# A change to a kernel

A Trainium2 kernel in raw Bass. Each change is traced through the code before it is run; then its result is given, and at the end why.

## The inputs

From the reference program:

~~~python
D_MODEL = 1024
BATCH = 1
SEQ = 512
DEPTH = 2
N_MIXERS = 2
N_LAYERS_A = (DEPTH + 1) // 2
N_LAYERS_B = DEPTH // 2
EPS = 1e-6
N_MOD = 6
MLA_HEADS = 16
Q_LORA = 512
KV_LORA = 256
QK_NOPE = 64
QK_ROPE = 32
V_HEAD = 64
ROPE_THETA = 10000.0
Q_BLOCK = 128
MASK_VALUE = -1e30
GDN_HEADS = 8
GDN_DK = 128
GDN_DV = 128
CONV_K = 4
CHUNK = 64
D_FF = 2816
N_EXPERTS = 8
TOP_K = 2
D_FF_EXPERT = 1408
MLA_IN = Q_LORA + KV_LORA + QK_ROPE
GDN_QKV = 2 * GDN_HEADS * GDN_DK + GDN_HEADS * GDN_DV
GDN_IN = GDN_QKV + GDN_HEADS * GDN_DV + 2 * GDN_HEADS
DEPTH_2 = 1
HEAD_DIM = 64
N_BRANCHES = 4
BRANCH_WIDTH = 256
RWKV_HEADS = 4
RWKV_WIDTH = RWKV_HEADS * HEAD_DIM
RWKV_DECAY_RANK = 64
RWKV_ICL_RANK = 64
RWKV_GATE_RANK = 128
RWKV_DECAY_SCALE = 0.606531
RWKV_LN_EPS = 64e-5
RWKV_COLS = 3 * RWKV_WIDTH + RWKV_DECAY_RANK + RWKV_ICL_RANK + RWKV_GATE_RANK
DIL_PATTERNS = ((128, 1), (512, 4), (2048, 16))
DIL_GROUPS = 3
DIL_HEADS_PER_GROUP = 4
DIL_QKV = DIL_HEADS * HEAD_DIM
def setup_inputs(seed=0):
    out = dict(first_inputs(seed))
    for name, value in second_inputs(seed + 1).items():
        if name != "x":
            out[name + "_2"] = value
    return out
def setup_inputs(seed=0):
    import zlib
    import numpy as np
    out = dict(_drawn_inputs(seed))
    spreads = {}
    factors = {'mla_q_norm': 6.69}
    for name, (base, spread) in spreads.items():
        noise = np.random.default_rng([zlib.crc32(name.encode()), seed]).standard_normal(out[name].shape)
        drawn = base * np.exp(spread * noise) if base else spread * noise
        out[name] = __import__('jax').numpy.asarray(drawn.astype(out[name].dtype))
    for name, factor in factors.items():
        out[name] = (out[name] * factor).astype(out[name].dtype)
    return out
~~~

## The kernel

This version passes the check below. Parts that the changes do not touch are left out, as marked.

~~~python
import math
from contextlib import ExitStack
import numpy as np
import concourse.bass as bass
from concourse import mybir
F32 = mybir.dt.float32
F32R = mybir.dt.float32r
I32 = mybir.dt.int32
ALU = mybir.AluOpType
ACT = mybir.ActivationFunctionType
AX = mybir.AxisListType.X
S = 512
P = 128
NEG = -1e30
FE = 1408
# ... lines 16 to 20 left out
def pieces(K, M, wide=2):
    out, off = [], 0
    KB, MB = K // P, M // P
# ... lines 24 to 26 left out
        step = -(-KB // -(-KB // most))
# ... lines 28 to 35 left out
    for _, k0, kc, m0, mw in pieces(K, M, wide):
# ... lines 37 to 53 left out
    sl = slopes(12).reshape(3, 4)
    for g, (win, d) in enumerate(DIL):
        ok = (rel >= 0) & (rel % d == 0) & (rel <= win)
# ... lines 57 to 64 left out
    half = 16
# ... lines 66 to 140 left out
        sl = slice(e * FE, (e + 1) * FE)
# ... lines 142 to 160 left out
        sl = slice(e * FE, (e + 1) * FE)
        w[f"gu2_{e}"] = interleave(g2[:, sl], u2[:, sl])
        w[f"dn2_{e}"] = d2[sl]
    ada = f("ada_w")
# ... lines 165 to 187 left out
MUL, ADD, SUB, MAX, MIN = ALU.mult, ALU.add, ALU.subtract, ALU.max, ALU.min
# ... lines 189 to 191 left out
    cond = [("ada0", n, True) for n in range(24)] + [("ada1", n, True) for n in range(24)]
    def w(name, ids):
        out.extend((name, n, False) for n in ids)
    def c(n):
        for _ in range(n):
            out.append(cond.pop(0))
# ... lines 198 to 249 left out
class Sem:
    def __init__(self, nc, name, known, core):
        self.h, self.name, self.core = nc.alloc_semaphore("s_" + name), name, core
        self.n, self.at, self.known, self.joined = 0, {}, known.get(name), 0
    def up(self, *events, by=1):
        self.n += by
        for e in events:
            self.at[(self.core.side, e) if self.core.side else e] = self.n
        return self.h, by
    def find(self, event):
        keys = [(self.core.side, event), event] if self.core.side else [event]
# ... lines 261 to 272 left out
    def has(self, event):
        return self.find(event) is not None
    def now(self):
        return self, self.n
class Seq:
    def __init__(self, eng):
        self.do, self.seen = eng, {}
    def wait_ge(self, *marks):
        for sem, value in marks:
            if value > self.seen.get(sem.name, 0):
                self.do.wait_ge(sem.h, value)
                self.seen[sem.name] = value
def tt(e, out, x, y, op):
    return e.do.tensor_tensor(out, x, y, op)
def ts(e, out, x, c0, c1, *ops):
    return e.do.tensor_scalar(out, x, c0, c1, *ops)
def stt(e, out, x, c, y, op0, op1):
    return e.do.scalar_tensor_tensor(out, x, c, y, op0, op1)
def act(e, out, x, f, **kw):
    return e.do.activation(out, x, f, **kw)
def free(use):
    return "free", use
# ... lines 295 to 297 left out
    def __init__(self, key, src, n, rs, gain, shift, dst, ring, src_ok, rs_ok, gain_ok=(), dst_ok=(), ring_ok=()):
        self.key, self.src, self.n, self.rs, self.gain, self.shift, self.dst, self.ring = key, src, n, rs, gain, shift, dst, ring
        self.src_ok, self.rs_ok, self.gain_ok, self.dst_ok, self.ring_ok = src_ok, rs_ok, gain_ok, dst_ok, ring_ok
class Core:
    def __init__(self, nc, d, items=None, stop=99):
        self.nc, self.d, self.stop = nc, d, stop
        self.known = items or {}
# ... lines 305 to 307 left out
        self.P, self.A, self.V, self.G = (self.sem(n) for n in ("matmuls", "scalar", "vector", "pool"))
        self.L = [self.sem(f"load{i}") for i in range(NST)]
# ... lines 310 to 321 left out
        self.use = {}
# ... lines 323 to 329 left out
    def at(self, name, shape, tile, dt=F32):
        return self.nc.alloc_sbuf_tensor_at(name, shape, dt, offset=BASE_SBUF + -(-int(tile * TILE) // 32) * 32)
    def memory(self):
        nc = self.nc
        self.ps = [nc.psum_tensor(f"ps{i}", [P, 512], F32).__enter__() for i in range(8)]
# ... lines 335 to 338 left out
        self.prm_all, self.cst_all = small[:, 0:n], small[:, n:n + cw]
# ... lines 340 to 342 left out
        self.cond = small[:, o + 160:o + 168]
# ... lines 344 to 360 left out
        self.sq = self.at("sq", [P, 512], 44)[:, :]
        part = self.at("part", [P, 2, 256], 45)
        self.part = [part[:, i, :] for i in range(2)]
    def c(self, n):
        return self.cst[n]
    def take(self, use, at=None):
# ... lines 367 to 369 left out
        before, self.prev[at], self.use[self.side, use] = self.prev[at], use, at
# ... lines 371 to 373 left out
    def bank(self, use):
        at = self.side, use
        return self.ps[self.use.get(at, self.known.get("use", {}).get(at, 0))]
# ... lines 377 to 379 left out
        name, n, _ = self.list[i]
        _, k0, kc, m0, mw = self.parts[name][n]
        return k0, kc, m0, mw
    def sync_load(self, upto):
        s = self.s
# ... lines 385 to 391 stand in the diff
            off, _, kc, _, mw = self.parts[name][n]
            w = kc * mw * P
            if k is not None:
                s.wait_ge(self.used(k))
            elif i >= FIRST and self.opens[self.slot[i]] == "gu0_0":
                s.wait_ge(self.P(("wo", 0)))
            if name[:3] in ("gu1", "dn1"):
                src = self.d[name[:3]].rearrange("(e f) -> e f", e=8)[bass.DynSlice(self.expert[int(name[4:])], 1), off:off + P * w]
                src = src.rearrange("e (p n) -> (e p) n", p=P)
            else:
                src = self.d[name][off:off + P * w].rearrange("(p n) -> p n", p=P)
            s.do.dma_start(self.stage(i)[:, 0:w], src).then_inc(*self.load(i).up(i, by=16))
# ... lines 404 to 406 left out
        for i, (name, n, _) in enumerate(self.list):
# ... lines 408 to 425 left out
    def load(self, i):
        return (self.L + self.E + self.M)[self.slot[i]]
# ... lines 428 to 434 stand in the diff
        return i, self.stage(i)[:, 0:kc * mw * P].rearrange("p (k m) -> p k m", k=kc)
    def after(self, i):
        return next((j for j in range(i + 1, min(i + NST, len(self.list))) if not self.list[j][2]), None)
    def cut(self, i, half):
        _, kc, _, mw = self.size(i)
        k = (0, (kc + 1) // 2, kc)
        return slice(k[half] * mw * P, k[half + 1] * mw * P), self.rank[i] % 2
    def act_split(self, j, half):
        a = self.a
        c, b = self.cut(j, half)
        a.wait_ge(self.load(j)(j))
# ... lines 446 to 458 left out
    def act_ahead(self, name, n, more=True, halves=4):
        for j, half in list(self.due("a", name, n, more))[:halves]:
            self.made["a"].add((j, half))
            self.act_split(j, half)
    def dve_ahead(self, name, n, more=True, halves=4):
        for j, half in list(self.due("v", name, n, more))[:halves]:
            self.made["v"].add((j, half))
            self.dve_split(j, half)
    def halved(self, i):
        _, kc, _, mw = self.size(i)
# ... lines 469 to 475 stand in the diff
        got, ids = {}, list(ids)
        for first in [ids[0:lead]] + [[n] for n in ids[lead:]]:
            todo = []
            for n in first:
                i = self.place[name, n]
                k0, kc, m0, mw = self.size(i)
                if k0 == 0:
                    got.update({m0 + m: self.take((key, m0 + m), at[m]) for m in range(mw)})
                todo += [(n, i, m, kk) for m in range(mw) for kk in range(kc)]
            if first == ids[0:lead]:
                todo.sort(key=lambda o: (0, o[3]) if o[3] < 3 else (o[1], o[3]))
            for step, (n, i, m, kk) in enumerate(todo):
                k0, kc, m0, mw = self.size(i)
                hi, lo, wt = self.halved(i)
                q, (ps, vacant) = k0 + kk, got[m0 + m]
# ... lines 491 to 496 stand in the diff
                z = self.mm(ps[:, :], wb, Xh[:, q, :], False, q == KB - 1)
                if kk == kc - 1:
                    last = not any(o[0] == n for o in todo[step + 1:])
                    z.then_inc(*self.P.up(*([(key, m0 + m)] if q == KB - 1 else []), *([("w", i)] if last else [])))
                yield
    def pe_gemm_tok(self, key, name, ids, X, ok):
        p = self.p
        Xh, Xl = X
        for n in ids:
            i = self.place[name, n]
            _, kc, _, mw = self.size(i)
            hi, lo, wt = self.halved(i)
# ... lines 509 to 518 left out
    def mm(self, out, lhsT, rhs, start=True, stop=True):
        return self.p.do.matmul(out, lhsT, rhs, start=start, stop=stop, skip_group_check=True)
# ... lines 521 to 524 left out
    def dve_ada(self, i, n):
        v, V = self.v, self.V
        k, w = self.raw(f"ada{i}", n)
        r = self.ada_sum(i, n)
        v.wait_ge(self.load(k)(k), self.A("cond"))
        if (i, n) not in self.early:
            v.wait_ge(self.P(("ada", i, n - 2) if n > 1 else ("ada", 0, 22 + n)))
        ts(v, r, w[:, 0, :], self.cond[:, 0:1], None, MUL).then_inc(*V.up())
        for kk in range(1, 8):
            if kk % 2 == 0:
                yield
# ... lines 536 to 541 stand in the diff
            _, vacant = self.take(use, at=6 if (i, c) == (0, 1) else 7)
            self.p.wait_ge(*vacant)
        return self.bank(use)
    def pe_ada(self, i, n):
        p = self.p
# ... lines 547 to 553 stand in the diff
    def pe_ada_raw(self, i, n):
        p = self.p
        c, o = n // 4, n % 4
        ps = self.mod_bank(i, c)
        k, w = self.raw(f"ada{i}", n)
        p.wait_ge(self.load(k)(k), self.A("cond"))
# ... lines 560 to 562 left out
        z.then_inc(*self.P.up(("w", k), ("ada", i, n)))
    def dve_mod(self, i, c, n=None):
        v, cols = self.v, slice(8 * c, 8 * c + 8)
        for o in range(4):
            v.wait_ge(self.P(("ada", i, 4 * c + o)))
        use = ("mod", i, c)
        tt(v, self.mod[i][:, cols], self.bank(use)[:, 0:8], self.prm[f"ab{i}"][:, cols], ADD).then_inc(*self.V.up(use, free(use)))
    def dve_gain(self, key, i, which, norm):
        v = self.v
        o = (i * 2 + (which > 0)) * 8
        dst = self.col[:, o:o + 8]
        v.wait_ge(self.V(("mod", i, which)), self.V(("mod", i, which + 1)))
        stt(v, dst, self.mod[i][:, 8 * which + 8:8 * which + 16], 1.0, self.prm[norm], ADD, MUL).then_inc(*self.V.up((key, "gain")))
# ... lines 576 to 583 left out
    def act_rstd(self, use, D, eps, dst, event, *marks, bias=None):
        a, A = self.a, self.A
        a.wait_ge(self.P(use), *marks)
        act(a, dst, self.bank(use)[:, :], ACT.Ln, bias=self.c(eps), scale=1.0 / D).then_inc(*A.up(free(use)))
# ... lines 588 to 597 stand in the diff
            z = self.mm(ps[:, :], ones, more[0], False, True)
        z.then_inc(*self.P.up(use))
    def ring_of(self, N, m):
        return N.ring[m % len(N.ring)], ([self.V((N.key, "l", m - len(N.ring)))] if m >= len(N.ring) else list(N.ring_ok))
    def dve_norm(self, N, after=None):
        v, V = self.v, self.V
# ... lines 604 to 614 left out
        for m in range(N.n):
            r, ok = self.ring_of(N, m)
# ... lines 617 to 621 left out
    def act_norm(self, N, after=None):
        a, A = self.a, self.A
# ... lines 624 to 640 left out
    def normed(self, key):
        return lambda q: [self.V((key, "l", q))]
# ... lines 643 to 648 left out
    def dve_add(self, key, m, src, g, mark, done=(), i=0, which=0):
        v, V = self.v, self.V
# ... lines 651 to 653 left out
        v, V = self.v, self.V
# ... lines 655 to 658 left out
    def act_square(self, key, m, ring, scale, *marks):
        a = self.a
        dst = ring[m % len(ring)] if m else self.sq
# ... lines 662 to 665 left out
class Mla:
    def mla(self):
        L = Space()
        L.X = tuple(self.at(n, [P, 8, 512], o, F32R) for n, o in (("xhi", 46), ("xlo", 54)))
        L.XK = tuple(t[:, 4:6, :] for t in L.X)
        L.V = self.at("mlav", [P, 4, 8, 192], 62)
        ot = self.at("mlao", [P, 4, 512], 74)
        early = [self.at(n, [P, 2, 512], o) for n, o in (("mlaoa", 52), ("mlaob", 60))]
        L.OT = [early[i % 2][:, i // 2, :] for i in range(4)] + [ot[:, i, :] for i in range(4)]
        low = self.at("mlaraw", [P, 4, 512], 84)
        L.raw = [low[:, i, :] for i in range(4)] + [ot[:, i, :] for i in range(4)]
        L.cs = self.at("rope", [P, 2, 512], 78)
        L.q = [self.at("mlaq", [96, 4, 512], 80)[:, i, :] for i in range(1)]
        q, k = self.at("mlaqh", [96, 4, 512], 80), self.at("mlakh", [96, 4, 512], 84)
        L.q, L.k = [q[:, i, :] for i in range(4)], [k[:, i, :] for i in range(4)]
        L.kr, L.tab = self.at("krope", [96, 512], 88)[:, :], self.at("tab", [P, 512], 89)[:, :]
        t, b, pt = self.at("tmp", [P, 4, 512], 90), self.at("prob", [P, 5, 512], 94), self.at("probt", [P, 4, 512], 99)
        L.tmp, L.sl, L.pt = [t[:, i, :] for i in range(4)], [b[:, i, :] for i in range(5)], [pt[:, i, :] for i in range(4)]
        L.rs, L.rq = L.sl[0], L.pt[0]
        L.XE = tuple(self.at(n, [P, 2, 512], o, F32R) for n, o in (("xkhi", 95), ("xklo", 97)))
        L.cols = [self.spare[:, 8 * i:8 * i + 8] for i in range(6)]
        L.scale = 96.0 ** -0.5
# ... lines 688 to 690 left out
        L.raw_ok = lambda m: self.V(("win", "raw", m))
        L.n1 = Norm("n1", lambda m: self.x[:, m, :], 8, L.rs, self.gain(0, 0), self.mod[0][:, 0:8], L.X, L.tmp,
                    lambda m: [self.Dx("x")], [self.A("rs1")], [self.V(("n1", "gain"))],
                    (), [self.P(("sqx", 7))])
        L.nq = Norm("nq", lambda m: L.raw[m], 4, L.rq, self.prm["qn"], None, L.X, L.tmp,
                    lambda m: [L.raw_ok(m)], [self.A("rsq")], (), [self.P(("win", 6))], [self.V("krope"), self.P("sumq")])
        L.nk = Norm("nk", lambda m: L.raw[4 + m], 2, L.rs, self.prm["kvn"], None, L.XE, [L.raw[6], L.raw[7]],
                    lambda m: [L.raw_ok(4 + m)], [self.A("rsk")])
# ... lines 699 to 701 left out
        self.mla_dve(L)
        self.mla_pool(L)
# ... lines 704 to 712 stand in the diff
        p.wait_ge(self.Dh[2]("constants head"))
        self.pe_ada(0, 0)
        self.pe_ada_raw(0, 2)
        self.pe_ada(0, 1)
        ps, vacant = self.take("sqx")
        for m in range(8):
            p.wait_ge(A(("sqx", m)), *vacant)
            self.mm(ps[:, :], self.c("ones"), L.tmp[2 + m % 2], m == 0, m == 7).then_inc(*P_.up(("sqx", m), *(["sqx"] if m == 7 else [])))
        for n in (3, 4, 5, 6, 7):
            (self.pe_ada_raw if n == 5 else self.pe_ada)(0, n)
        for step, _ in enumerate(self.pe_gemm("win", "win", (2, 0, 1, 3), L.X, self.normed("n1"))):
# ... lines 724 to 728 left out
        for _ in self.mla_project(L, 0):
            pass
        self.banks(range(3))
        units = self.mla_units()
        more = None
        def scores(n):
# ... lines 735 to 737 left out
            p.wait_ge(*vacant, A(("qe", h)), V(("qe", h)), A(("ke", h)), V("turned"))
            self.mm(ps[:, 0:w], L.q[k][:, i * P:(i + 1) * P], L.k[k][:, 0:w]).then_inc(*P_.up(("s", n)))
        def turn(n):
            w = (units[n][1] + 1) * P
            ps, vacant = self.take(("t", n))
            p.wait_ge(*vacant, A(("e", n)))
            for c in range(0, w, P):
                z = self.tr(ps[:, c:c + P], L.sl[n % 5][:, c:c + P])
# ... lines 746 to 752 stand in the diff
            p.wait_ge(A(free(("t", n))), A(("v", h // 4, 3)), self.G("ones"))
# ... lines 754 to 776 stand in the diff
        (c0, c1), (h0, h1), (k0, k1) = self.heads
        n, w = self.prm_all.shape[1], self.cst_all.shape[1]
        a.do.dma_start(self.prm_all[:, c0:c1], self.d["prm"][:, c0:c1]).then_inc(*self.Dh[0].up("c", by=16))
        a.do.dma_start(self.x[:, :, :], self.d["x"].rearrange("(p k n) -> p k n", p=P, k=8)).then_inc(*self.Dx.up("x", by=16))
        a.do.dma_start(self.cst_all[:, 0:k1 - n], self.d["cst"][:, 0:k1 - n]).then_inc(*self.Dh[2].up("constants head", by=16))
        a.do.dma_start(self.prm_all[:, h0:h1], self.d["prm"][:, h0:h1]).then_inc(*self.Dh[1].up("params head", by=16))
        a.wait_ge(self.Dh[0]("c"))
        act(a, self.cond, self.prm["c"], ACT.Silu).then_inc(*A.up("cond"))
# ... lines 785 to 797 left out
        for pos, n in enumerate((2, 0, 1, 3)):
# ... lines 799 to 807 left out
            if pos == 1:
                a.wait_ge(V("angles"))
                act(a, L.cs[:, :, :], L.cs[:, :, :], ACT.Sin).then_inc(*A.up("sin"))
# ... lines 811 to 814 left out
        def heads(n):
            self.act_ahead("wv", n)
            for t in range(4):
                use = ("wv", n, t)
                a.wait_ge(P_(use))
                dst = L.V[:, t, 2 * n:2 * n + 2, :].rearrange("p g (s c) -> p g s c", c=64)[:, :, 0:3:2, :]
                act(a, dst, self.bank(use)[:, 0:256].rearrange("p (g s c) -> p g s c", g=2, s=2), ACT.Copy).then_inc(*A.up(free(use), ("v", n, t)))
        self.act_ahead("wv", 0)
# ... lines 823 to 842 stand in the diff
            a.wait_ge(P_(("o", 4 * h + 3)), *([V(("od", h - 2))] if h > 1 else [V(("nq", "l", 3))]))
            act(a, r, self.bank(("oh", h))[low, :], ACT.Ln).then_inc(*A.up())
            a.wait_ge(A.now())
# ... lines 846 to 854 stand in the diff
            if 3 <= n < 67:
                u = n - 3
                w = (units[u][1] + 1) * P
# ... lines 858 to 861 left out
            if n < 64:
# ... lines 863 to 880 stand in the diff
                self.act_ahead("wo", 0, n == 63)
        self.across_act(L, 7)
        for n in range(4):
            self.act_ahead("wo", n)
            for m in (2 * n, 2 * n + 1):
                self.act_square("wo", m, L.tmp[0:2], 1.0, *([V("posread")] if m == 0 else []))
        self.last_square = L.tmp[1], A(("wo", "q", 7))
    def across_act(self, L, m):
        marks = [self.V(("od", 2 * m)), self.V(("od", 2 * m + 1)), self.P((("k", 7), 0))]
        if m > 5:
            marks.append(self.V(("ot", "l", m - 6)))
        self.act_high("ot", L.X, m, L.OT[m], *marks)
    def mla_pool(self, L):
# ... lines 894 to 899 stand in the diff
        v.wait_ge(self.Do("pos"))
        v.do.tensor_copy(ang, self.sq.bitcast(I32)).then_inc(*V.up("posread"))
        v.wait_ge(V.now())
        ts(v, ang, ang, self.c("inv"), None, MUL).then_inc(*V.up())
        v.wait_ge(V.now())
        ts(v, turns, ang, 1.0 / (2 * math.pi), None, MUL).then_inc(*V.up())
        big = 1.5 * 2.0 ** 23
        v.wait_ge(V.now())
        ts(v, turns, turns, big, None, ADD).then_inc(*V.up())
        v.wait_ge(V.now())
        ts(v, turns, turns, big, None, SUB).then_inc(*V.up())
# ... lines 911 to 927 left out
    def mla_dve(self, L):
        v, V, P_, A = self.v, self.V, self.P, self.A
        cos, sin = L.cs[:, 0, :], L.cs[:, 1, :]
# ... lines 931 to 942 left out
        for pos, n in enumerate((2, 0, 1, 3)):
# ... lines 944 to 950 left out
            for m in range(2 * n, min(2 * n + 2, 7)):
                use = ("win", m)
                v.wait_ge(P_(use))
                if m < 6:
                    v.do.tensor_copy(L.raw[m], self.bank(use)[:, :]).then_inc(*V.up(free(use), ("win", "raw", m)))
                    if m not in (0, 4):
                        r, s = (None, L.pt[1], L.pt[2], L.pt[3], None, L.tmp[2])[m], L.tmp[0 if m < 4 else 1]
                        v.wait_ge(A(("win", "sq", 0 if m < 4 else 4)), A(("win", "sq", m)), V.now())
                        tt(v, s, s, r, ADD).then_inc(*V.up(("win", "sum", m)))
                else:
                    b, r, r2 = self.bank(use), L.tmp[2], L.tmp[3]
                    v.wait_ge(V.now())
                    tt(v, r[0:32, :], b[0:32, :], cos[0:32, :], MUL).then_inc(*V.up())
                    tt(v, r2[0:32, :], b[32:64, :], sin[32:64, :], MUL).then_inc(*V.up(free(use)))
                    v.wait_ge(V.now())
                    tt(v, L.kr[64:96, :], r[0:32, :], r2[0:32, :], ADD).then_inc(*V.up("krope"))
        self.dve_ahead("wv", 0)
        self.dve_norm(L.nq, lambda m: self.dve_ahead("wv", m))
        for m in range(2):
            self.dve_low("nk2", L.XK, m, L.raw[6 + m])
# ... lines 971 to 1005 stand in the diff
                w = (units[n][1] + 1) * P
                c, sl = L.cols[n % 6], L.sl[n % 5]
# ... lines 1008 to 1034 stand in the diff
        for n in range(4):
            self.dve_ahead("wo", n)
            for m in (2 * n, 2 * n + 1):
                self.dve_add("wo", m, self.bank(("wo", m))[:, :], self.mod[0][:, 16:24], P_(("wo", m)), [free(("wo", m))], 0, 2)
                if m:
                    self.dve_sum("wo", m - 1, L.tmp[0:2])
class Ffn:
    def ffn_space(self):
        L = Space()
        L.X = tuple(self.at(n, [P, 8, 512], o, F32R) for n, o in (("fxhi", 46), ("fxlo", 54)))
        L.H = tuple(self.at(n, [P, 11, 512], o, F32R) for n, o in (("fhhi", 62), ("fhlo", 73)))
        L.acc = self.at("facc", [P, 8, 512], 84)
        t = self.at("ftmp", [P, 6, 512], 92)
        L.tmp = [t[:, i, :] for i in range(6)]
        L.rs = self.at("frs", [P, 512], 98)[:, :]
        return L
    def ffn_pe(self, L, layer, between=None, start=None):
        V = self.V
# ... lines 1053 to 1059 stand in the diff
                    for j in ids:
                        between(e, j)
            k = f"dn{layer}_{e}"
            for n in range(0, 8, 2):
                for _ in self.pe_gemm(k, k, [n, n + 1], L.H, lambda q: [V(((layer, e), "l", q))]):
                    pass
    def ffn_act(self, L, layer, end, between=None, scaled=False):
        a, A, P_, V = self.a, self.A, self.P, self.V
        for e in range(2):
            k = f"gu{layer}_{e}"
            for j in range(11):
# ... lines 1071 to 1073 left out
                r, r2 = L.tmp[2 * j % 6], L.tmp[(2 * j + 1) % 6]
# ... lines 1075 to 1097 left out
    def ffn_dve(self, L, layer, end, between=None, scaled=None):
        v, V, P_, A = self.v, self.V, self.P, self.A
        for e in range(2):
            k = f"gu{layer}_{e}"
            for j in range(11):
# ... lines 1103 to 1105 left out
                r, r2 = L.tmp[2 * j % 6], L.tmp[(2 * j + 1) % 6]
# ... lines 1107 to 1139 left out
    def ffn0(self):
        L = self.ffn_space()
        tmp, mark = L.tmp, list(self.fence)
        L.n = Norm("n2", lambda m: self.x[:, m, :], 8, L.rs, self.gain(0, 3), self.mod[0][:, 24:32], L.X, tmp,
                   lambda m: [self.V(("wo", "x", m))], [self.A("rs2")], [self.V(("n2", "gain"))], mark, mark)
# ... lines 1145 to 1152 left out
        self.ffn0_act(L)
        self.ffn0_dve(L, adas, ends)
# ... lines 1155 to 1161 stand in the diff
        self.ffn_pe(L, 0, between)
    def ffn0_act(self, L):
# ... lines 1164 to 1178 left out
        self.last_square = L.tmp[1], self.A(("f0", "q", 7))
# ... lines 1180 to 1198 left out
        L = Space()
        L.X = tuple(self.at(n, [P, 8, 512], o, F32R) for n, o in (("lxhi", 62), ("lxlo", 70)))
        L.H = tuple(self.at(n, [P, 11, 512], o, F32R) for n, o in (("lhhi", 46), ("lhlo", 78)))
# ... lines 1202 to 1229 left out
    def ffn2_act(self, L):
# ... lines 1231 to 1233 left out
        def end(m):
            dst = L.tmp[m % 2] if m else self.sq
# ... lines 1236 to 1241 left out
    def ffn2_dve(self, L):
# ... lines 1243 to 1248 left out
        for m in range(8):
            y, own = L.acc[:, m, :], m in (2, 5, 7)
            dst = self.bank(("dn2_1", m))[:, :] if own else y
# ... lines 1252 to 1260 left out
class Gdn:
    LEVELS = (2, 4, 8, 16, 32, 64)
    def gdn(self):
# ... lines 1264 to 1277 left out
        mark = list(self.fence)
# ... lines 1279 to 1287 left out
        more = self.at("gmore", [P, 9, 512], 94)
# ... lines 1289 to 1305 left out
        self.gdn_out_dve(L)
        self.fence = [s.now() for s in (self.P, self.A, self.V, self.G)]
# ... lines 1308 to 1315 stand in the diff
            pass
        ps, vacant = self.take("bat")
# ... lines 1318 to 1324 left out
        self.mm(ps[:, 32:64], self.c("ones"), L.sm(1)).then_inc(*P_.up("gsum"))
# ... lines 1326 to 1426 left out
    def gdn_ada(self, L):
        done, n = {}, 0
# ... lines 1429 to 1434 left out
    def gdn_pe(self, L):
        p, P_, A, V, G = self.p, self.P, self.A, self.V, self.G
        done = self.gdn_ada(L)
        tri, ident, ones = self.c("tri"), self.c("ident"), self.c("ones")
        p.wait_ge(*self.fence)
        for r, live in enumerate(L.rounds):
            if r == self.TAIL:
                self.banks((0, 1, 2, 3, 6))
                L.go = self.pe_gemm("go", "go", [0], L.X, lambda q: [V(("gy", "l", q))], at=(4, 5))
            for h, st in live:
                A0, A1, A2, A3 = L.lane[h % 4]
                ak, at = L.ak[h], L.at[h]
# ... lines 1447 to 1453 stand in the diff
                    p.wait_ge(A(("gb", h)), *vg)
# ... lines 1455 to 1460 left out
                elif st == 2:
# ... lines 1462 to 1471 left out
                        z = self.tr(b4[:, s], vF[:, s])
# ... lines 1473 to 1479 stand in the diff
                elif 3 < st < 16 and st % 2 == 0:
                    b, vac = self.take(("x1", h, st))
                    p.wait_ge(G(("lev", h, st)), *vac)
# ... lines 1483 to 1489 left out
                elif 3 < st < 16:
                    p.wait_ge(A(free(("x1", h, st - 1))))
                    if st < 15:
                        b1, vac = self.take(("T", h, st))
# ... lines 1494 to 1498 left out
                    b2, vac = self.take(("TT", h, st))
# ... lines 1500 to 1513 left out
                elif st == 26:
                    b, vac = self.take(("go", "t", h))
# ... lines 1516 to 1519 left out
                elif 17 <= st < 24:
                    c, half = (0, 1) if st == 17 else ((st - 16) // 2, (st - 16) % 2)
                    s, state = S[c], L.state[h % 4]
                    S0 = state[:, P * (c % 2):P * (c % 2) + P]
                    if half == 0:
                        b, vac = self.take(("vn", h, c))
# ... lines 1526 to 1529 left out
                    b, vac = self.take(("oc", h, c))
# ... lines 1531 to 1538 left out
                    if c < 3:
                        b2, vac = self.take(("S", h, c + 1))
# ... lines 1541 to 1548 left out
    def gdn_act(self, L):
# ... lines 1550 to 1554 left out
        for r, live in enumerate(L.rounds):
# ... lines 1556 to 1558 left out
            for h, st in live:
                A0, A1, A2, A3 = L.lane[h % 4]
# ... lines 1561 to 1617 left out
        def modulation():
            for n in range(12, 24):
                yield from self.dve_ada(1, n)
# ... lines 1621 to 1769 left out
class Moe:
# ... lines 1771 to 1817 left out
    def route_pe(self, L):
# ... lines 1819 to 1841 left out
        self.mm(ps[:, 32:64], self.c("ones"), L.f(6)).then_inc(*P_.up("ranks"))
        for m in range(5, 8):
            turn(m)
        self.pe_came(L, 0)
# ... lines 1846 to 1852 stand in the diff
    def route_act(self, L):
        a, A, P_, V = self.a, self.A, self.P, self.V
# ... lines 1855 to 1858 left out
        act(a, L.rst, self.bank("total")[:, 0:4], ACT.Copy, scale=1.0 / P).then_inc(*A.up("rst", free("total")))
        def norm(m):
            r = L.tmp[m]
            a.wait_ge(V(("rn", m)))
            act(a, r, r, ACT.Identity, bias=self.mod[1][:, 24 + m:25 + m]).then_inc(*A.up(("rn", m)))
        norm(0)
        norm(1)
        for m in range(8):
# ... lines 1867 to 1869 left out
            src = self.bank(("hr", m))[:, :].rearrange("p (c n) -> p c n", c=4)
# ... lines 1871 to 1875 left out
    def route_dve(self, L):
# ... lines 1877 to 1895 left out
        def first(src, mx, cand, pick, ms):
# ... lines 1897 to 1928 left out
        places = s64[:, 0:32].rearrange("p (c e) -> p c e", c=4)
# ... lines 1930 to 2337 left out
class Branches:
# ... lines 2339 to 2429 left out
    def units_pe(self, U, between=None):
# ... lines 2431 to 2437 left out
        def turn(n):
            W = U.width(n)
# ... lines 2440 to 2466 left out
    def turned(self, U, n, e):
        for o in range(0, U.width(n), 512):
            w, use, (eng, done) = min(512, U.width(n) - o), (U.key, "t", n, o), U.evac(n, o)
            if eng is not e:
                continue
            e.wait_ge(self.P(use), *U.part_ok(n, o))
            if e is self.a:
                act(e, U.part(n, o)[:, 0:w], self.bank(use)[:, 0:w], ACT.Copy).then_inc(*done.up(free(use)))
            else:
                e.do.tensor_copy(U.part(n, o)[:, 0:w], self.bank(use)[:, 0:w]).then_inc(*done.up(free(use)))
# ... lines 2477 to 2573 left out
        def load(h):
            for g, tb in enumerate(D.tab[h % 2]):
                a.do.dma_start(tb, self.d["tab"][1 + 4 * g + h][:, 512 - tb.shape[1]:512]).then_inc(*self.Dd[h % 2][g].up(("tab", h, g), by=16))
# ... lines 2577 to 2863 left out
        def load(m):
            i = (m - 1) % 4
            a.do.dma_start(M.g[i], L.gz[4 * m:4 * m + 4].rearrange("n p f -> p n f")).then_inc(*self.Dr[i].up(("gz", m), by=16))
# ... lines 2867 to 2935 left out
class Rwkv:
    LEVELS = (2, 4, 8, 16, 32)
    def rwkv(self, L):
# ... lines 2939 to 2973 left out
        self.rwkv_scan_pool(R)
# ... lines 2975 to 2981 stand in the diff
        def feed(n):
            for _ in range(n):
                next(gates, None)
# ... lines 2985 to 3123 left out
    def rwkv_solve_pe(self, L, R):
        p, P_, A, V, G = self.p, self.P, self.A, self.V, self.G
        S = [slice(i * P, (i + 1) * P) for i in range(4)]
# ... lines 3127 to 3148 left out
        for live in R.rounds:
            for h, st in live:
                m, hp, hc = R.head(h)
                T, TT, B = R.lane[h % 3]
# ... lines 3153 to 3186 left out
    def rwkv_solve_act(self, L, R):
# ... lines 3188 to 3196 left out
        for r, live in enumerate(R.rounds):
            gates.run(14 + 2 * r)
            for h, st in live:
                m, hp, hc = R.head(h)
                T, TT, B = R.lane[h % 3]
# ... lines 3202 to 3211 left out
    def rwkv_solve_dve(self, R):
# ... lines 3213 to 3221 left out
        for r, live in enumerate(R.rounds):
            gates.run(14 + 2 * r)
            for h, st in live:
                m, hp, hc = R.head(h)
                T, TT, B = R.lane[h % 3]
# ... lines 3227 to 3235 left out
    def rwkv_solve_pool(self, R):
# ... lines 3237 to 3241 left out
        for live in R.rounds:
            for h, st in live:
                T, TT, B = R.lane[h % 3]
# ... lines 3245 to 3441 left out
~~~

## The check

Each version is built for the chip and then run in the instruction-level simulator with its race detector on. The run must end, and the outputs must be finite and agree with the reference within bounds. A version can fail by a data race, a semaphore race, a deadlock, NaN or inf, wrong values, a read of memory that it has not written, or a refusal by the build. The simulator fills memory that was never written with NaN and refuses most reads of bytes that still belong to an earlier tile.

## Change 1, to the kernel above

~~~diff
--- before.py
+++ after.py
@@ -385,7 +385,7 @@
         while self.sent < min(upto, len(self.list)):
             i = self.sent
             k = self.prior(i)
-            if self.stop < 9 and self.P.known and k is not None and not (self.V.has(("lo", k, 1)) or self.V.has(("raw", k)) or self.P.has(("w", k))):
+            if self.stop < 9 and self.P.known and k is not None and not (self.V.has(("lo", k, 1)) or self.V.has(("raw", k)) or self.G.has(("raw", k)) or self.P.has(("w", k))):
                 return
             self.sent += 1
             name, n, _ = self.list[i]
@@ -428,7 +428,7 @@
     def used(self, i):
         if not self.list[i][2]:
             return self.V(("lo", i, 1))
-        return self.V(("raw", i)) if self.V.has(("raw", i)) else self.P(("w", i))
+        return self.V(("raw", i)) if self.V.has(("raw", i)) else self.G(("raw", i)) if self.G.has(("raw", i)) else self.P(("w", i))
     def raw(self, name, n):
         i = self.place[name, n]
         _, kc, _, mw = self.size(i)
@@ -469,7 +469,10 @@
         b = self.rank[i] % 2
         hi, lo = (t[:, b, 0:kc * mw * P].rearrange("p (k m) -> p k m", k=kc) for t in (self.wh, self.wl))
         return hi, lo, lambda kk: self.V(("lo", i, int(kk >= (kc + 1) // 2)))
-    def pe_gemm(self, key, name, ids, X, ok, at=(None, None), lead=1):
+    def pe_busy(self, ps, n):
+        for _ in range(n):
+            self.mm(ps[:, :], self.c("ones"), self.cst_all[:, 0:512])
+    def pe_gemm(self, key, name, ids, X, ok, at=(None, None), lead=1, busy=0):
         p = self.p
         Xh, Xl = X
         KB = WSHAPE[name][0] // P
@@ -491,6 +494,8 @@
                 wa, wb = hi[:, kk, m * P:(m + 1) * P], lo[:, kk, m * P:(m + 1) * P]
                 if q == 0:
                     p.wait_ge(*vacant)
+                    if step == 0 and first == ids[0:lead]:
+                        self.pe_busy(ps, busy)
                 p.wait_ge(wt(kk), *ok(q))
                 self.mm(ps[:, :], wa, Xh[:, q, :], q == 0, False)
                 self.mm(ps[:, :], wa, Xl[:, q, :], False, False)
@@ -536,6 +541,17 @@
             v.wait_ge(V.now())
             stt(v, r, w[:, kk, :], self.cond[:, kk:kk + 1], r, MUL, ADD).then_inc(*V.up(*([("raw", k), ("part", i, n)] if kk == 7 else [])))
         yield
+    def pool_ada(self, i, n):
+        g, G = self.g, self.G
+        k, w = self.raw(f"ada{i}", n)
+        r = self.part[n % 2]
+        g.wait_ge(self.load(k)(k), self.A("cond"), self.P(("ada", i, n - 2)))
+        for kk in range(8):
+            ts(g, w[:, kk, :], w[:, kk, :], self.cond[:, kk:kk + 1], None, MUL).then_inc(*G.up())
+        for half in (4, 2, 1):
+            g.wait_ge(G.now())
+            dst, done = (w[:, 0:half, :], ()) if half > 1 else (r, [("raw", k), ("part", i, n)])
+            tt(g, dst if half > 1 else r, w[:, 0:half, :] if half > 1 else w[:, 0, :], w[:, half:2 * half, :] if half > 1 else w[:, 1, :], ADD).then_inc(*G.up(*done))
     def mod_bank(self, i, c):
         use = ("mod", i, c)
         if (0, use) not in self.use:
@@ -547,7 +563,7 @@
         c, o = n // 4, n % 4
         ps = self.mod_bank(i, c)
         r = self.ada_sum(i, n)
-        p.wait_ge(self.V(("part", i, n)))
+        p.wait_ge(self.G(("part", i, n)) if self.G.has(("part", i, n)) else self.V(("part", i, n)))
         for m in range(2):
             z = self.mm(ps[:, 2 * o + m:2 * o + m + 1], r[:, m * P:(m + 1) * P], self.c("ones")[:, 0:1])
         z.then_inc(*self.P.up(("ada", i, n)))
@@ -588,10 +604,12 @@
         a.wait_ge(A.now())
         kw = {} if bias is None else {"bias": bias}
         act(a, dst, dst, ACT.Exp, scale=-0.5, **kw).then_inc(*A.up(event))
-    def pe_total(self, use, src, mark, ones=None, more=None):
+    def pe_total(self, use, src, mark, ones=None, more=None, busy=0):
         ps, vacant = self.take(use)
         ones = self.c("ones") if ones is None else ones
-        self.p.wait_ge(mark, *vacant)
+        self.p.wait_ge(*vacant)
+        self.pe_busy(ps, busy)
+        self.p.wait_ge(mark)
         z = self.mm(ps[:, :], ones, src, True, more is None)
         if more:
             self.p.wait_ge(more[1])
@@ -704,9 +722,9 @@
         self.fence = [s.now() for s in (self.P, self.A, self.V, self.G)]
         self.x_ok = [self.V(("wo", "x", 7))]
     def mla_units(self):
-        return [(h, i) for h in range(16) for i in range(4)]
+        return [(h, i) for h in range(16) for i in (3, 2, 0, 1)]
     def mla_project(self, L, g):
-        yield from self.pe_gemm(("q", g), "wq", [g], L.X, self.normed("nq"), (5, 6))
+        yield from self.pe_gemm(("q", g), "wq", [g], L.X, self.normed("nq"), (5, 6), lead=0)
         yield from self.pe_gemm(("k", g), f"wk{g}", [0], L.XK, self.normed("nk2"), (5, 6))
     def mla_pe(self, L):
         p, P_, A, V = self.p, self.P, self.A, self.V
@@ -746,7 +764,7 @@
             z.then_inc(*P_.up(("t", n)))
         def values(n):
             h, i = units[n]
-            if i == 0:
+            if n % 4 == 0:
                 _, vacant = self.take(("oh", h), at=3 + h % 2)
                 p.wait_ge(*vacant)
             ps, side = self.bank(("oh", h)), slice(64 * (h % 2), 64 * (h % 2) + 128)
@@ -754,23 +772,26 @@
             for j in range(i + 1):
                 z = self.mm(ps[:, i * P:(i + 1) * P], L.V[:, j, h // 2, side], L.pt[n % 4][:, j * P:(j + 1) * P], j == 0, j == i)
             z.then_inc(*P_.up(("o", n)))
+        def project(count):
+            for _ in range(count):
+                next(more, None)
+        places = ((1, 0, 1), (0, 0, 0), (1, 0, 1), (0, 1, 1), (0, 0, 0), (2, 0, 0), (0, 2, 0), (0, 0, 0))
         for n in range(64 + 4):
             if n % 8 == 0:
                 more = self.mla_project(L, n // 8 + 1) if n < 56 else iter(())
             if n < 64:
                 scores(n)
-            if n % 8 in (1, 2, 3, 4):
-                next(more, None)
+            project(places[n % 8][0])
             if 3 <= n < 67:
                 turn(n - 3)
-            if n % 8 in (1, 2, 3, 4, 5, 6):
-                next(more, None)
+            project(places[n % 8][1])
             if n > 3:
                 values(n - 4)
+            project(places[n % 8][2])
             if n >= 8 and (n - 8) % 4 == 0 and (n - 8) // 4 < 12:
                 self.pe_ada(0, 8 + (n - 8) // 4)
         self.banks(range(7))
-        for _ in self.pe_gemm("wo", "wo", range(4), L.X, lambda q: [V(("ot", "l", q))]):
+        for _ in self.pe_gemm("wo", "wo", range(4), L.X, lambda q: [V(("ot", "l", q))], busy=2):
             pass
     def mla_act(self, L):
         a, A, P_, V = self.a, self.A, self.P, self.V
@@ -823,20 +844,16 @@
         self.act_norm(L.nq, heads)
         for m in range(2):
             self.act_high("nk2", L.XK, m, L.raw[6 + m], P_(("win", 6)))
-        def queries(g):
+        def queries(g, h):
             use = (("q", g), 2 * g)
             a.wait_ge(P_(use))
             if g >= 2:
                 a.wait_ge(P_(("s", 8 * (g - 2) + 7)))
-            for h in range(2):
-                k = (2 * g + h) % 4
-                act(a, L.q[k][0:64, :], self.bank(use)[64 * h:64 * h + 64, :], ACT.Copy).then_inc(*A.up(("qe", 2 * g + h), *([free(use)] if h else [])))
-        def keys(g):
+            act(a, L.q[(2 * g + h) % 4][0:64, :], self.bank(use)[64 * h:64 * h + 64, :], ACT.Copy).then_inc(*A.up(("qe", 2 * g + h), *([free(use)] if h else [])))
+        def keys(g, h):
             use = (("k", g), 0)
             a.wait_ge(P_(use))
-            for h in range(2):
-                k = (2 * g + h) % 4
-                act(a, L.k[k][0:64, :], self.bank(use)[64 * h:64 * h + 64, :], ACT.Copy).then_inc(*A.up(("ke", 2 * g + h), *([free(use)] if h else [])))
+            act(a, L.k[(2 * g + h) % 4][0:64, :], self.bank(use)[64 * h:64 * h + 64, :], ACT.Copy).then_inc(*A.up(("ke", 2 * g + h), *([free(use)] if h else [])))
         def share(h):
             top, low = slice(64 * (h % 2), 64 * (h % 2) + 64), slice(64 - 64 * (h % 2), 128 - 64 * (h % 2))
             r = L.tmp[2][top, :]
@@ -846,9 +863,11 @@
             act(a, r, r, ACT.Exp, scale=-1.0).then_inc(*A.up(("share", h)))
         units = self.mla_units()
         self.act_ahead("wq", 0)
-        queries(0)
+        queries(0, 0)
+        queries(0, 1)
         self.act_ahead("wk0", 0)
-        keys(0)
+        keys(0, 0)
+        keys(0, 1)
         self.act_ahead("wq", 1, False)
         for n in range(64 + 4):
             g = n // 8 + 1
@@ -863,18 +882,20 @@
                 w = (units[n][1] + 1) * P
                 sl = L.sl[n % 5]
                 a.wait_ge(V(("nm", n)))
-                act(a, sl[:, 0:w], sl[:, 0:w], ACT.Exp, bias=L.cols[n % 6][:, 5:6], scale=L.scale).then_inc(*A.up(("e", n)))
+                act(a, sl[:, 0:w], sl[:, 0:w], ACT.Exp, bias=L.cols[n % 6][:, 0:1], scale=-1.0).then_inc(*A.up(("e", n)))
+            if n % 8 == 1 and g < 8:
+                self.act_ahead(f"wk{g}", 0, False)
+            if n % 8 == 2 and g < 8:
+                queries(g, 0)
             if n % 8 == 4 and g < 8:
-                self.act_ahead(f"wk{g}", 0, False)
-                queries(g)
+                queries(g, 1)
             if n % 8 == 6 and g < 8:
-                keys(g)
-            if n > 3:
-                h, i = units[n - 4]
-                if i == 3:
-                    share(h)
-            if n % 8 == 7 and g < 7:
+                keys(g, 0)
+                keys(g, 1)
+            if n % 8 == 4 and g < 7:
                 self.act_ahead("wq", g + 1, False)
+            if n > 3 and n % 4 == 3:
+                share((n - 4) // 4)
             if 56 <= n < 63:
                 self.across_act(L, n - 56)
             if n in (61, 63):
@@ -894,6 +915,8 @@
         g = self.g
         g.wait_ge(self.V(("mod", 0, 1)))
         g.do.memset(L.V[:, :, :, 64:128], 1.0).then_inc(*self.G.up("ones"))
+        for n in range(8, 20):
+            self.pool_ada(0, n)
     def rope_angles(self, L, between):
         v, V, A = self.v, self.V, self.A
         ang, turns = L.pt[2], L.pt[3]
@@ -971,35 +994,32 @@
         v.wait_ge(V("krope"))
         for k in range(4):
             v.do.tensor_copy(L.k[k][64:96, :], L.kr[64:96, :]).then_inc(*V.up("turned"))
-        def queries(g):
-            use, r, r2 = (("q", g), 2 * g + 1), L.tmp[0], L.tmp[1]
-            b = self.bank(use)
+        def turned(g, part):
+            use, r = (("q", g), 2 * g + 1), L.tmp[part]
+            s = slice(64 * part, 64 * part + 64)
             v.wait_ge(P_(use), V.now())
-            tt(v, r[0:64, :], b[0:64, :], cos[0:64, :], MUL).then_inc(*V.up())
-            tt(v, r2[0:64, :], b[64:128, :], sin[64:128, :], MUL).then_inc(*V.up(free(use)))
-            v.wait_ge(V.now())
-            if g >= 2:
-                v.wait_ge(P_(("s", 8 * (g - 2) + 7)))
-            for h in range(2):
-                s = slice(32 * h, 32 * h + 32)
-                tt(v, L.q[(2 * g + h) % 4][64:96, :], r[s, :], r2[s, :], ADD).then_inc(*V.up(("qe", 2 * g + h)))
+            tt(v, r[0:64, :], self.bank(use)[s, :], (cos, sin)[part][s, :], MUL).then_inc(*V.up(*([free(use)] if part else [])))
+        def queries(g, h):
+            v.wait_ge(V.now(), *([P_(("s", 8 * (g - 2) + 7))] if g >= 2 else []))
+            s = slice(32 * h, 32 * h + 32)
+            tt(v, L.q[(2 * g + h) % 4][64:96, :], L.tmp[0][s, :], L.tmp[1][s, :], ADD).then_inc(*V.up(("qe", 2 * g + h)))
         units = self.mla_units()
         self.dve_ahead("wq", 0)
-        queries(0)
+        turned(0, 0)
+        turned(0, 1)
+        queries(0, 0)
+        queries(0, 1)
         self.dve_ahead("wk0", 0)
         self.dve_ahead("wq", 1, False)
         v.wait_ge(self.Dt[0]("tab"))
-        def modulation():
-            for n in range(8, 20):
-                yield from self.dve_ada(0, n)
-                if n % 4 == 0 and n > 8:
-                    self.dve_mod(0, n // 4 - 1)
+        def modulation(n):
+            if n in (22, 38):
+                self.dve_mod(0, 2 if n < 32 else 3)
         def weigh(h):
             top = slice(64 * (h % 2), 64 * (h % 2) + 64)
             b = self.bank(("oh", h))
             v.wait_ge(A(("share", h)))
             tt(v, L.OT[h // 2][top, :], b[top, :], L.tmp[2][top, :], MUL).then_inc(*V.up(("od", h), free(("oh", h))))
-        more = modulation()
         for n in range(64 + 4):
             g = n // 8 + 1
             if n < 64:
@@ -1008,27 +1028,26 @@
                 v.wait_ge(P_(("s", n)))
                 if n >= 5:
                     v.wait_ge(P_(("t", n - 5)))
-                v.do.tensor_tensor_reduce(sl[:, 0:w], self.bank(("s", n))[:, 0:w], L.tab[:, 512 - w:512], 1.0, NEG, ADD, MAX, c[:, 0:1]).then_inc(
-                    *V.up(free(("s", n))))
-                v.wait_ge(V.now())
-                ts(v, c[:, 5:6], c[:, 0:1], -L.scale, None, MUL).then_inc(*V.up(("nm", n)))
-            if n % 8 == 4 and g < 8:
+                v.do.tensor_tensor_reduce(sl[:, 0:w], self.bank(("s", n))[:, 0:w], L.tab[:, 512 - w:512], -L.scale, -NEG, ADD, MIN, c[:, 0:1]).then_inc(
+                    *V.up(free(("s", n)), ("nm", n)))
+            if n % 8 == 3 and g < 8:
                 self.dve_ahead(f"wk{g}", 0, False)
-                queries(g)
-            if n > 3:
-                h, i = units[n - 4]
-                if i == 3:
-                    weigh(h)
-            if n % 8 == 7 and g < 7:
+            if n % 8 == 5 and g < 8:
+                turned(g, 0)
+                turned(g, 1)
+            if n % 8 == 6 and g < 8:
+                queries(g, 0)
+            if n % 8 == 7 and g < 8:
+                queries(g, 1)
+            if n % 8 == 6 and g < 7:
                 self.dve_ahead("wq", g + 1, False)
-            if n > 1:
-                next(more, None)
+            if n > 3 and n % 4 == 3:
+                weigh((n - 4) // 4)
+            modulation(n)
             if 56 <= n < 63:
                 self.dve_low("ot", L.X, n - 56, L.OT[n - 56])
             if n in (61, 63):
                 self.dve_ahead("wo", 0, n == 63)
-        for _ in more:
-            pass
         self.dve_mod(0, 4)
         self.dve_gain("n2", 0, 3, "nf0")
         self.dve_low("ot", L.X, 7, L.OT[7])
@@ -1053,7 +1072,7 @@
         for e in range(2):
             k = f"gu{layer}_{e}"
             for ids in [[0, 1]] + [[j] for j in range(2, 11)]:
-                for b, _ in enumerate(self.pe_gemm(k, k, ids, L.X, self.normed(L.n.key), lead=2)):
+                for b, _ in enumerate(self.pe_gemm(k, k, ids, L.X, self.normed(L.n.key), lead=2, busy=0 if e or len(ids) == 1 else 4 if layer else 3)):
                     if start and e == 0 and len(ids) > 1:
                         start(b)
                 if between:
@@ -1155,7 +1174,7 @@
         self.fence = [s.now() for s in (self.P, self.A, self.V, self.G)]
         self.x_ok = [self.V(("f0", "x", 7))]
     def ffn0_pe(self, L, sums):
-        self.pe_total("xs2", self.sq, self.V(("wo", "t", 6)), more=self.last_square)
+        self.pe_total("xs2", self.sq, self.V(("wo", "t", 6)), more=self.last_square, busy=1)
         def between(e, j):
             if (e, j) in sums:
                 self.pe_ada(*sums[e, j])
@@ -1308,8 +1327,8 @@
         self.x_ok = [self.V(("go", "x", 7))]
     def gdn_in_pe(self, L):
         p, P_, A = self.p, self.P, self.A
-        self.pe_total("xs3", self.sq, self.V(("f0", "t", 6)), more=self.last_square)
-        for k, _ in enumerate(self.pe_gemm("gin", "gin", range(16), L.X, self.normed("n3"), lead=2)):
+        self.pe_total("xs3", self.sq, self.V(("f0", "t", 6)), more=self.last_square, busy=2)
+        for k, _ in enumerate(self.pe_gemm("gin", "gin", range(16), L.X, self.normed("n3"), lead=2, busy=3)):
             if k in (95, 143, 191, 239):
                 self.pe_ada(1, 6 + k // 48 + (k > 94))
         for _ in self.pe_gemm("gba", "gba", [0], L.X, self.normed("n3")):
@@ -1447,7 +1466,7 @@
                 qF, kF, vF = L.qkv[:, h, :], L.qkv[:, 8 + h, :], L.qkv[:, 16 + h, :]
                 S = [slice(c * P, (c + 1) * P) for c in range(4)]
                 if st == 1:
-                    self.pe_total(("gq", h), A1, A(("gq", h)))
+                    self.pe_total(("gq", h), A1, A(("gq", h)), busy=0)
                     self.pe_total(("gk", h), A2, A(("gk", h)))
                     bg, vg = self.take(("bg", h))
                     bb, vb = self.take(("bb", h))
@@ -1473,7 +1492,9 @@
                     z.then_inc(*P_.up(*(("b", i, h) for i in range(1, 5))))
                 elif st == 3:
                     b, vac = self.take(("tt", h))
-                    p.wait_ge(G(("tt", h)), *vac)
+                    p.wait_ge(*vac)
+                    self.pe_busy(b, {0: 2, 4: 2}.get(h, 0))
+                    p.wait_ge(G(("tt", h)))
                     for s in S:
                         z = self.tr(b[:, s], A3[:, s])
                     z.then_inc(*P_.up(("tt", h)))
@@ -1846,7 +1867,9 @@
     def pe_came(self, L, n):
         p, P_, V = self.p, self.P, self.V
         ps, vacant = self.take(("came", n), at=4 + n)
-        p.wait_ge(V(("pick", n)), *vacant)
+        p.wait_ge(*vacant)
+        self.pe_busy(ps, (2, 3, 0, 0)[n])
+        p.wait_ge(V(("pick", n)))
         for c in range(4):
             z = self.mm(ps[:, 0:1], L.pick[n][:, c, :], self.c("tok")[:, c:c + 1], c == 0, c == 3)
         z.then_inc(*P_.up(("came", n)))
@@ -2975,7 +2998,7 @@
         self.fence = [s.now() for s in (self.P, self.A, self.V, self.G)]
     def rwkv_in_pe(self, L, R):
         p, P_, A, V = self.p, self.P, self.A, self.V
-        for _ in self.pe_gemm("rw", "rw", range(4), L.X, L.ok, lead=2):
+        for _ in self.pe_gemm("rw", "rw", range(4), L.X, L.ok, lead=2, busy=7):
             pass
         self.banks(range(6))
         gates = self.flow_pe(L, GATES[0])
~~~

### Trace

1. Hunks in order.
- `sync_load`, `used`: a slot may be released by `G(("raw", k))`.
- `pe_busy`: dummy matmuls of `ones` with `cst_all[:, 0:512]` into a PSUM bank. `pe_gemm` gets `busy`.
- `pool_ada`: Pool forms the ada partial sums in the stage slot, result in `part[n % 2]`. `pe_ada` waits on G for them.
- `pe_total`: takes the bank, runs busy matmuls, then waits for `mark`.
- `mla_units`: order (3, 2, 0, 1). `mla_project`: `lead=0`. `values`: take at `n % 4 == 0`. `places` schedules projections. `wo` has busy=2.
- ACT: `queries`, `keys` per head, bias `cols[..][:, 0:1]`, scale -1; new trips.
- Pool: twelve `pool_ada`. DVE: `turned` and `queries`, negated reduce, `dve_mod` at trips 22 and 38.
- FFN, xs2, xs3, gin, gdn st 1 and 3, `pe_came`, rw: busy counts.

2. Does `pool_ada` order its own work? It waits `self.load(k)(k), self.A("cond"), self.P(("ada", i, n - 2))`. Eight `ts` touch disjoint w[:, kk]. Then half=4: w[0:4] += w[4:8] after `G.now()`; half=2: w[0:2] += w[2:4] after another; half=1: r = w[0] + w[1] after a third. Each cross-core or same-engine dependency has a wait on the latest count. All operands are SBUF fp32, with a [P,1] pointer scalar, and no PSUM. The sum is over all eight kk. Closed.

3. Who else holds `part`? n=8 waits for PE's ada 6, n=9 for ada 7, n=19 for ada 17. PE's `pe_ada` waits for `G(("part", i, n))`. The later `dve_ada(0, 20)` waits for `P(("ada", 0, 18))`, which itself followed Pool's write. `ada_sum` is not printed; the old `dve_ada` guard on n-2 fits the two-entry ring. Closed.

4. Is the stage slot refilled too early? The events `("raw", k)` sit on the last tt, which waited for all before. `used` returns the V mark if V has it, else G's, else `P(("w", i))`. V no longer produces "raw" for ada0 8 to 19, so G's is chosen. The body of `find` is left out; the existing code depends on `known` in the same way. Closed.

5. Can Pool stall the load queue? Old DVE began ada m at trip 2+4(m-8) and waited for PE ada m-2, issued at PE trip 4m-32 from m = 10 on and before the loop for m = 8 and 9. Beside `A("cond")`, and `V(("mod", 0, 1))` before the first, Pool needs only that same PE event and the load. Slots are therefore released no later in dependency terms. PE needs ada 8 at trip 8 and ada 19 at trip 52; of PE's trips, all Pool needs is ada 17 from trip 44. No cycle.

6. Bank 7 for mod chunks: chunk 2 is ada 8..11, PE trips 8..20; DVE reads at 22; PE takes chunk 3 at trip 24. Chunk 3 ends at 36, DVE reads at 38, PE takes chunk 4 at 40. Chunk 4 ends at 52 and is read after the loop. No wait points forward to a trip blocked by it.

7. `lead=0`: the first list is [] and equals ids[0:0], so an empty sort; then [g] runs in m, kk order. With KB=4 and two m blocks that is 8 steps, and k has 2: 10. `places` sums to 2+0+2+2+0+2+2+0 = 10. Every projection step is issued.

8. Deadlock of the new attention schedule, trips modulo 8. Block 2g ends at step 4, PE trip 2. ACT reads half 0 at trip 2 and half 1 at trip 4, freeing bank 5. Key steps 9 and 10 at PE trip 6 need that free, and V's wk split from trip 3. Block 2g+1 ends at step 8, PE trip 5, just after `scores`; `turned` reads it at DVE trip 5. ACT's wq split at trip 4 needs `P(("w"...))` of the previous wq, also PE trip 5 step 8. Before it PE needs only score 5's bank: with banks 0..2 rotating, that bank's predecessor is t(0), copied at ACT trip 3. No ring. Keys at ACT trip 6 follow PE's trip 6 steps. All q and k are ready before scores of the next eight.

9. Are q buffers overwritten early? Head 2g+h uses slot (2g+h) % 4, last read by score 8(g-2)+4h+3. Both engines wait for `P(("s", 8 * (g - 2) + 7))`. Keys rely on the later PE event `(("k", g), 0)`, and the Trainium skill's TensorE page states that MATMULs start and complete in program order. `turned` and `queries` wait `V.now()` around tmp 0 and 1, and `free` of bank 6 comes on the second read. Fine.

10. Unit order. For h=0 the widths are 512, 384, 128, 256. `values` writes column block i with `j == 0` as start. A start clears bits, not data (the Trainium skill's PSUM page), so finished blocks survive any order. `share(0)` runs at trip 7 after `P(("o", 3))`; `weigh(0)` likewise. Bank 3+h%2 is taken at n=0, 4, 8. Masks depend on w only. Closed.

11. Softmax. The tile becomes -scale(s+tab), the minimum is -scale·max, and exp(-tile + min) = exp(scale(s+tab) - scale·max). Masked entries are near +1e29, giving exp of about -1e29 = 0; the start +1e30 loses to any true score. This reads the first float as multiplying the sum; the previous 1.0 leaves that unshown and the Trainium skill does not say. The column ring of 6 is guarded by `P(("t", n - 5))`, which followed exp n-5.

12. Busy matmuls. Each comes after its `vacant` wait, and the real group opens with start or a transpose, so the data is replaced. gtt writes all four transposes; came uses column 0 with start. Operands are fp32 SBUF, 512 columns, one bank. Are columns 0:512 of the constants loaded by `wo`? Only the head has a printed PE wait. The remaining load and its waits are in left-out lines; that they order it before `wo` is likely. Nothing printed shows a width under 512.

13. No printed line yields a fault. The riskiest new access is the 512-column constant read, ordered at least for the head by `p.wait_ge(self.Dh[2]("constants head"))`; the next is Pool's in-place reduction, closed by `g.wait_ge(G.now())`. The negated reduce is algebraically consistent. The forecast is that the version passes.

Verdict before the run: it passes the check (chance of passing: 80 in 100).

### Result

The version passed the check.

## Why change 1 passed

A near version deadlocked:

~~~text
DeadlockException: Deadlock detected!
simulate(): machine quiescent with 24 timeline(s) still parked — deadlock:
  core 0 I-103: parked on SemWait { wait: SyncWait { sync_type: semaphore, id: 102, ant_name: Some("s_vector"), wait_mode: sem_ge_imm, wait_value: Some(152), wait_reg: None }, receive_overhead_ns: 0 }
  core 0 I-1894: parked on SemWait { wait: SyncWait { sync_type: semaphore, id: 100, ant_name: Some("s_matmuls"), wait_mode: sem_ge_imm, wait_value: Some(54), wait_reg: None }, receive_overhead_ns: 8 }
[cut]
~~~

From that version to this one:

~~~diff
--- before.py
+++ after.py
@@ -725,5 +725,5 @@
         return [(h, i) for h in range(16) for i in (3, 2, 0, 1)]
     def mla_project(self, L, g):
-        yield from self.pe_gemm(("q", g), "wq", [g], L.X, self.normed("nq"), (5, 6))
+        yield from self.pe_gemm(("q", g), "wq", [g], L.X, self.normed("nq"), (5, 6), lead=0)
         yield from self.pe_gemm(("k", g), f"wk{g}", [0], L.XK, self.normed("nk2"), (5, 6))
     def mla_pe(self, L):
~~~

The easiest place to break was the query projection that runs between attention scores. ACT calls `queries(g, 0)` at trip 2 modulo 8 and waits for the first query block. `places` issues projection steps 1 and 2 at PE trip 0, 3 and 4 at trip 2, 5 and 6 at trip 3, 7 and 8 at trip 5.

`lead=0` skips `todo.sort(...)`, so the four kk of block m=0 come first and end at step 4, in PE trip 2. With the default `lead=1` the sort gives kk 0 of both blocks, then kk 1, and so on. Block 0 then ends at step 7, in PE trip 5, after `scores(5)`.

PE does not get that far. In trip 4 `values(0)` waits for `A(free(("t", 0)))`, the copy of turn 0, which ACT makes in trip 3 (`u = n - 3`; the copy itself is left out), behind its wait in trip 2. Score 5 would need the same copy if the three banks rotate (`take` is partly left out). ACT waits for PE and PE for ACT. The code gives this rule: no engine may wait for an event that the other issues only after a later step of the first.

The near version's message shows waits on `s_vector` 152 and `s_matmuls` 54. It names no events and is cut, so the pairing is likely. The only differing line is `lead=0`, so the run ties the deadlock to this order. The near version on a chip is not run.

The trace in hindsight. Steps 7 and 8 decided it: the unsorted order, then "Block 2g ends at step 4, PE trip 2" and the bank of score 5 freed at ACT trip 3. The cause is right, though step 13 ranks the constant read as riskiest and omits this order.

Step 8 is false in "Before it PE needs only score 5's bank": PE also waits for `A(("e", n))` in `turn(1)` and for `A(free(("t", n)))` in `values(0)`. Those come from ACT trips 1 and 3, before the split at trip 4, so the conclusion stands. In the near version the wait in `values(0)`, at PE trip 4, comes before the one for score 5's bank.

The pass settles the doubts of steps 11 and 12, the reduce's scaling and the 512 constant columns, for the simulator only. Steps 3, 4, 8 and 12 rested partly on left-out lines.

To carry over. When a projection is interleaved step by step with work that shares banks with another engine, find the step at which each output block finishes under the actual sort order, and check that its consumer's wait does not stand before the release that the issuing engine needs to reach that step.
